# A change to a kernel

A Trainium2 kernel in raw Bass. Each change is traced through the code before it is run; then its result is given, and at the end why.

## The inputs

From the reference program:

~~~python
D_MODEL = 1024
BATCH = 1
SEQ = 256
DEPTH = 1
RET_HEADS = 4
RET_DK = 256
RET_DV = 512
RET_CHUNK = 128
RET_QK_W = RET_HEADS * RET_DK
RET_V_W = RET_HEADS * RET_DV
ATT_GROUPS = ((128, 1), (512, 4), (2048, 16))
N_ATT_GROUPS = len(ATT_GROUPS)
ATT_HEADS_PER_GROUP = 4
ATT_HEAD_DIM = 128
ATT_GROUP_W = ATT_HEADS_PER_GROUP * ATT_HEAD_DIM
N_ATT_HEADS = N_ATT_GROUPS * ATT_HEADS_PER_GROUP
REL_BUCKETS = 32
REL_MAX_DIST = 2048
D_FF = 4 * D_MODEL
N_BRANCHES = 2
RMS_EPS = 1e-6
GN_EPS = 1e-5
ROPE_BASE = 10000.0
IN_SIZES = ([RET_QK_W, RET_QK_W, RET_V_W, RET_V_W]
            + [ATT_GROUP_W] * (3 * N_ATT_GROUPS)
            + [D_MODEL] * N_BRANCHES)
IN_COLS = sum(IN_SIZES)
IN_OFFSETS = [sum(IN_SIZES[:i + 1]) for i in range(len(IN_SIZES) - 1)]
DEPTH_2 = 2
MLA_HEADS = 8
MLA_NOPE = 64
MLA_ROPE = 32
MLA_V = 64
MLA_Q_RANK = 256
MLA_KV_RANK = 128
Q_BLOCK = 128
POS_MAX_OFFSET = 4096
MLSTM_HEADS = 4
MLSTM_DH = 64
MLSTM_CHUNK = 64
M_INIT = -1e30
TOP_K = 2
def setup_inputs(seed=0):
    out = dict(first_inputs(seed))
    for name, value in second_inputs(seed + 1).items():
        if name != "x":
            out[name + "_2"] = value
    return out
def setup_inputs(seed=0):
    import zlib
    import numpy as np
    out = dict(_drawn_inputs(seed))
    spreads = {}
    factors = {'norm1_g': 3.435,
     'ret_gn_g': 5.767,
     'ret_gn_b': 5.675,
     'norm2_g': 2.747,
     'mla_q_norm_2': 8.0,
     'mla_kv_norm_2': 8.0,
     'mlstm_norm_2': 8.0,
     'ssd_conv_b_2': 8.0,
     'ssd_d_2': 8.0,
     'ssd_norm_2': 6.902,
     'router_group_b_2': 8.0,
     'router_expert_b_2': 7.161}
    for name, (base, spread) in spreads.items():
        noise = np.random.default_rng([zlib.crc32(name.encode()), seed]).standard_normal(out[name].shape)
        drawn = base * np.exp(spread * noise) if base else spread * noise
        out[name] = __import__('jax').numpy.asarray(drawn.astype(out[name].dtype))
    for name, factor in factors.items():
        out[name] = (out[name] * factor).astype(out[name].dtype)
    return out
~~~

## The kernel

This version passes the check below. Parts that the changes do not touch are left out, as marked.

~~~python
from contextlib import ExitStack
import concourse.bass as bass
import numpy as np
from concourse import mybir
F32 = mybir.dt.float32
F32R = mybir.dt.float32r
I32 = mybir.dt.int32
ALU = mybir.AluOpType
ACT = mybir.ActivationFunctionType
AX = mybir.AxisListType
P = 128
S = 256
TOK = S // P
D = 1024
KC = D // P
NT = 512
RH, RDK, RDV = 4, 256, 512
# ... lines 18 to 20 left out
BUCKETS, MAX_DIST = 32, 2048
FF_TILES = 4096 // NT
LAYERS = 2
# ... lines 24 to 32 left out
ALPHA = (2 * LAYERS) ** 0.25
ROW_B, ROW_LO = 32, 64
# ... lines 35 to 78 left out
UNITS = U_LAYERS + LAYERS * L_UNITS
# ... lines 80 to 100 left out
R_FINAL = R_NORM2 + TOK
R_LAYERS = R_FINAL + 1
LR = 7
# ... lines 104 to 108 left out
HALVES = 2
# ... lines 110 to 113 left out
for _n, _w in (("ln1_g", D), ("ln1_b", D), ("ln2_g", D), ("ln2_b", D), ("q_norm", 256), ("kv_norm", 128),
# ... lines 115 to 121 left out
IN2 = {"cq": 0, "ckv": 256, "kr": 384, "mg": 416, "dt": 432, "xbc": 512, "z": 1280,
       "mq": 1536, "mk": 1792, "mv": 2048, "mo": 2304}
# ... lines 124 to 143 left out
def program(nc, A):
    ctx = ExitStack()
    with ctx:
# ... lines 147 to 162 left out
        x_sb = sb("x_sb", [P, TOK, D])
# ... lines 164 to 172 left out
        G = pb("G", [P, 2, NT])
        AC = pb("AC", [P, 4, NT])
        T = pb("T", [P, 2, NT])
        AC_tok = AC[:, :, :].rearrange("p (t c) n -> p t (c n)", t=TOK)
# ... lines 177 to 189 left out
        x_ready = sem("x_ready")
# ... lines 191 to 208 left out
        sumsq_ready = sem("sumsq_ready")
# ... lines 210 to 340 left out
        var = [sm[:, 16 + t:17 + t] for t in range(TOK)]
        ccol, csil = sm[:, 0:8], sm[:, 8:16]
        ssq = sm[:, 200:204]
# ... lines 344 to 362 left out
        row2 = {n: mod[:, a:b] for n, (a, b) in ROW2.items()}
# ... lines 364 to 406 left out
        mv = sm[:, 304:336].rearrange("p (k n) -> p k n", n=2)
# ... lines 408 to 446 left out
        def _(sp):
            def piece(at, s):
                src = A["w_stream"][at] if isinstance(at, int) else A["w_stream"][bass.ds(at, 1), :, :].rearrange("o p n -> p (o n)")
                sp.dma_start(w_raw[:, s * PIECE:(s + 1) * PIECE, :].rearrange("p u n -> p (u n)"), src).then_inc(raw_landed[s], 16)
# ... lines 451 to 459 left out
            for s in range(n_ring):
# ... lines 461 to 464 left out
                if s == 1:
                    sp.dma_start(x_sb[:, :, :], A["x"].rearrange("b (t p) d -> p (b t) d", p=P)).then_inc(x_loaded, 16)
# ... lines 467 to 509 left out
            def expert_piece(at, s):
                src = A["w_expert"][bass.ds(at, 1), :, :].rearrange("o p n -> p (o n)")
                sp.dma_start(w_raw[:, s * PIECE:(s + 1) * PIECE, :].rearrange("p u n -> p (u n)"), src).then_inc(raw_landed[s], 16)
            for l in range(LAYERS):
# ... lines 514 to 532 left out
            for t in range(TOK):
                for b in range(HALVES):
                    cols = slice(b * NT, (b + 1) * NT)
                    sp.wait_ge(x_ready, HALVES * (LAYERS * TOK + t) + b + 1)
                    sp.dma_start(A["out"][0, t * P:(t + 1) * P, cols], x_sb[:, t, cols]).then_inc(out_stored, 16)
            sp.wait_ge(out_stored, 16 * TOK * HALVES)
        @block.gpsimd
        def _(pool):
            pool.memset(mod[:, 2 * D:], 0.0).then_inc(mod_cleared_b, 1)
            def lo(n, k, width):
                raw = raw_slot(n + k) if isinstance(n, int) else k % RAW
                pool.wait_ge(hi_ready, n + (k + 1))
                for a in range(0, UNIT, width):
                    cols = slice(a, a + width)
                    i = pool.tensor_tensor(w_lo[:, k % SLOTS, cols], w_raw[:, raw, cols],
                                           w_hi[:, k % SLOTS, cols].bitcast(F32), ALU.subtract)
# ... lines 549 to 573 left out
            for l in range(LAYERS):
# ... lines 575 to 589 left out
                pool.tensor_tensor(w_hi[:, s, ROUTER:2 * ROUTER], w_raw[:, raw_slot(n + L_ROUTER), SCALED:SCALED + ROUTER],
                                   w_hi[:, s, 0:ROUTER].bitcast(F32), ALU.subtract).then_inc(lo_ready, 1)
        @block.scalar
        def _(act):
            def hi(n, k):
# ... lines 595 to 600 left out
                if isinstance(n, int) and n >= U_LAYERS and (n + k - U_LAYERS) % L_UNITS == L_ROUTER:
                    act.wait_ge(router_scaled, (n + k - U_LAYERS) // L_UNITS + 1)
                    act.activation(w_hi[:, k % SLOTS, 0:ROUTER], w_raw[:, raw, SCALED:SCALED + ROUTER], ACT.Copy).then_inc(hi_ready, 1)
                else:
                    act.activation(w_hi[:, k % SLOTS, :], w_raw[:, raw, :], ACT.Copy).then_inc(hi_ready, 1)
# ... lines 606 to 608 left out
            def turn_hi(n, dst, c0, nch, free=None):
                for t in range(TOK):
# ... lines 611 to 613 left out
                    act.activation(dst[:, c0:c0 + nch, t * P:(t + 1) * P],
                                   T[:, t, 0:nch * P].rearrange("p (c n) -> p c n", n=P), ACT.Copy).then_inc(t_hi, 1)
# ... lines 616 to 628 left out
            def square(at, t, c):
                act.wait_ge(res_ready, at + HALVES * t + c + 1)
                act.activation(h_sb[:, t, c * NT:(c + 1) * NT], x_sb[:, t, c * NT:(c + 1) * NT], ACT.Square,
                               accum_out=ssq[:, HALVES * t + c:HALVES * t + c + 1]).then_inc(sumsq_ready, 1)
            def turn_hi_x(n, t, amid=None):
                for b in range(2):
# ... lines 635 to 637 left out
                    act.activation(xT_hi[:, 4 * b:4 * b + 4, t * P:(t + 1) * P],
                                   T[:, b, :].rearrange("p (c n) -> p c n", n=P), ACT.Copy).then_inc(t_hi, 1)
# ... lines 640 to 648 left out
            def mod_rows(i):
                act.wait_ge(mod_sum, i + 1)
                v = ADA_ORDER[i]
                act.activation(mod[:, v * D:(v + 1) * D].rearrange("p (b n) -> p b n", b=2), G[:, :, :], ACT.Copy).then_inc(mod_out, 1)
# ... lines 653 to 658 left out
            for h in range(N_AH):
                act.wait_ge(bias_row, h + 1)
                act.activation(bias_vec[:, h, :], row_banks[h % len(row_banks)], ACT.Copy).then_inc(bias_rows_out, 1)
            act.wait_ge(x_loaded, 16)
            for t in range(TOK):
                i = act.activation(h_sb[:, t, :], x_sb[:, t, :], ACT.Square, accum_out=sm[:, 16 + t:17 + t])
            i.then_inc(sumsq_ready, 1)
            root(0, sm[:, 16:18])
            def half_rows(c, shift, scale):
                act.wait_ge(scale_sum, c + 1)
                act.activation(mod1[:, c, 1, :], scale, ACT.Copy).then_inc(scale_out, 1)
                act.wait_ge(mod_sum, c + 1)
                act.activation(mod1[:, c, 0, :], shift, ACT.Copy).then_inc(mod_out, 1)
            def turned_half(c):
                for t in range(TOK):
                    act.wait_ge(t_ready, T_H1 + HALVES * c + t + 1)
                    act.activation(xT_hi[:, 4 * c:4 * c + 4, t * P:(t + 1) * P],
                                   turn_bank(c, t).rearrange("p (c n) -> p c n", n=P), ACT.Copy).then_inc(t_hi, 1)
# ... lines 677 to 685 left out
            for j in range(1, N_RET_IN + 1):
                early = 1 if 7 <= j < 7 + RH else 0
                copies = [(q, tk) for q in turned_at.get(j, ()) for tk in range(TOK)]
                def turned(q, tk):
                    act.wait_ge(rqk_ready, 2 * q + tk + 1)
                    act.activation(qkT[:, 4 * q:4 * (q + 1), tk * P:(tk + 1) * P],
                                   T[:, tk, :].rearrange("p (c n) -> p c n", n=P), ACT.Copy).then_inc(rqk_out, 1)
# ... lines 693 to 704 left out
                if 6 <= j < 6 + RH:
                    h = j - 6
                    act.wait_ge(ro_ready, h + 1)
                    act.activation(tile(h), AC[:, 2:4, :], ACT.Copy).then_inc(ro_out, 1)
# ... lines 709 to 715 left out
            def load_bias(q):
# ... lines 717 to 720 left out
                for t, (c0, n) in enumerate(((0, P), (P, S))):
                    a = S - 1 - t * P
                    src = flat[:, a:a + P * (2 * S - 1)].rearrange("h (p n) -> p h n", n=2 * S - 1)[:, :, 0:n]
                    act.dma_start(rel[g][:, :, c0:c0 + n], src).then_inc(rel_loaded[g], 16)
# ... lines 725 to 727 left out
            for p in range(-UP, N_POS):
                if p < N_POS - 1:
                    his(POS0 + p + SLOTS, POS0 + p + SLOTS + 1)
                if turn_at(p):
# ... lines 732 to 734 left out
                    act.activation(aqkT[g % 2][:, 4 * qk:4 * qk + 4, tk * P:(tk + 1) * P],
                                   T[:, n % 2, :].rearrange("p (c n) -> p c n", n=P), ACT.Copy).then_inc(aqk_out, 1)
                    n_turned += 1
                k = head_at(p, 1)
                if k is not None:
# ... lines 740 to 742 left out
                    act.activation(a_e[:, k % 2, 0:P], scr[:, k % 2, 0:P], ACT.Exp, bias=anm[:, 2 * k:2 * k + 1],
                                   accum_out=aden[:, 2 * k:2 * k + 1])
                    act.activation(a_e[:, k % 2, P:384], scr[:, k % 2, P:384], ACT.Exp, bias=anm[:, 2 * k + 1:2 * k + 2],
                                   accum_out=aden[:, 2 * k + 1:2 * k + 2]).then_inc(ae_ready, 1)
                k = head_at(p, 5)
                if k is not None:
                    g, h = k // AH, k % AH
                    act.wait_ge(ao_ready, k + 1)
                    act.activation(tile(3 * g)[:, :, h * ADH:(h + 1) * ADH],
                                   AC[:, 3, 0:256].rearrange("p (t n) -> p t n", t=TOK), ACT.Copy).then_inc(ao_out, 1)
# ... lines 753 to 764 left out
            def mods_and_root(q):
# ... lines 766 to 769 left out
                if q == 4:
                    square(0, 0, 0)
                    square(0, 0, 1)
                    root(R_NORM2, var[0])
# ... lines 774 to 777 left out
            root(R_NORM2 + 1, var[1])
# ... lines 779 to 783 left out
            act.dma_start(row2["ln2_g"], A["norm_f_g"].partition_broadcast(P)).then_inc(normf_loaded, 16)
# ... lines 785 to 800 left out
            act.activation(alpha_i[:, :], ident[:, :], ACT.Copy, scale=ALPHA)
# ... lines 802 to 808 left out
            root(R_FINAL, var[0])
            for l in range(LAYERS):
                n = l * L_UNITS + U_LAYERS
                t = l * LT + T_LAYERS
                r = l * LR + R_LAYERS
# ... lines 814 to 821 left out
                root(r, var[1])
# ... lines 823 to 825 left out
                act.wait_ge(x_ready, HALVES * (l * TOK + TOK))
# ... lines 827 to 830 left out
                for tk in range(TOK):
                    act.activation(HB[:, tk, 0:256], P2[:, tk, 0:256], ACT.Square, accum_out=sm[:, 200 + tk:201 + tk])
                    i = act.activation(HB[:, tk, 256:384], P2[:, tk, 256:384], ACT.Square, accum_out=sm[:, 202 + tk:203 + tk])
# ... lines 834 to 838 left out
                act.activation(ea, row2["a_log"], ACT.Exp).then_inc(sp_exp, 1)
# ... lines 840 to 842 left out
                for tk in range(TOK):
                    act.wait_ge(unit_used, done(n + L_UQ))
                    kv = (G if tk == 0 else T)[:, :, :].rearrange("p c (h d) -> p (c h) d", d=NOPE + MV)
                    act.activation(KF[:, tk, :].rearrange("p (h d) -> p h d", d=QD)[:, :, 0:NOPE], kv[:, :, 0:NOPE], ACT.Copy)
                    act.activation(V2[:, tk, :].rearrange("p (h d) -> p h d", d=MV), kv[:, :, NOPE:], ACT.Copy).then_inc(kv_out, 1)
                his(L_REST + 2, L_REST + SLOTS, n)
                def turned(m):
                    qk, tk, hg = m // 4, m // 2 % 2, m % 2
                    act.wait_ge(mqkT_ready, l * 8 + m + 1)
                    act.activation((mqT, mkT)[qk][0:QD, 4 * hg:4 * hg + 4, tk * P:(tk + 1) * P],
                                   T[0:QD, m % 2, :].rearrange("p (c n) -> p c n", n=P), ACT.Copy).then_inc(mqkT_out, 1)
                def to_xpad(m):
                    act.wait_ge(sx_T, l * 3 + m + 1)
                    if m < 2:
                        dst, src = xpad[:, 0:4, 2 + m * P:2 + (m + 1) * P], T[:, m, :].rearrange("p (c n) -> p c n", n=P)
                    else:
                        dst, src = xpad[:, 4:6, 2:2 + S], T[:, 0, :].rearrange("p (c n) -> p c n", n=S)
                    act.activation(dst, src, ACT.Copy).then_inc(sx_out, 1)
                def mla_eT(h):
# ... lines 862 to 864 left out
                    act.activation(meT[:, h % 2, :], T[:, h % 2, :], ACT.Copy).then_inc(meT_out, 1)
                def lqk_copies():
                    for tk in range(TOK):
                        act.wait_ge(lqk_T, l * TOK + tk + 1)
                        for c in range(4):
                            i = act.activation(lqkT[c][:, tk * P:(tk + 1) * P], AC[:, tk, c * P:(c + 1) * P], ACT.Copy)
                        i.then_inc(lqk_out, 1)
                for p in range(N_POS2 + 1):
# ... lines 873 to 876 left out
                    if 0 <= h < MH:
# ... lines 878 to 880 left out
                        for tk in range(TOK):
                            i = act.activation(me[:, h % 2, tk, :], AC[:, 2, tk * S:(tk + 1) * S], ACT.Exp, scale=QD ** -0.5,
                                               bias=mnm[:, 2 * h + tk:2 * h + tk + 1], accum_out=mden[:, 2 * h + tk:2 * h + tk + 1])
# ... lines 884 to 895 left out
                    if p == 5:
                        to_xpad(2)
                        act.wait_ge(rows_T, l + 1)
                        act.activation(mrow, T[:, 1, 0:S], ACT.Copy).then_inc(rows_out, 1)
                    if p == 7:
                        act.activation(masks_r, masks, ACT.Copy)
                        act.activation(sel_r, sel, ACT.Copy)
                        act.activation(ident_r, ident[:, :], ACT.Copy)
                    if p == 6:
                        act.wait_ge(pad_ready, l + 1)
                        act.wait_ge(sx_out, l * 3 + 3)
                        for c in range(XBC_CH):
                            i = act.activation(xc[:, c, :], xpad[:, c, 0:S], ACT.Copy, scale=cv_w[:, c, 0:1])
                        i.then_inc(tap_out, 1)
                    if p == 8:
                        act.wait_ge(unit_used, n + done(L_REST + 2 * UP))
                        act.activation(P2[:, :, 3 * NT:4 * NT], AC[:, 0:2, :], ACT.Copy).then_inc(g_free, 1)
# ... lines 913 to 915 left out
                for c in range(XBC_CH):
                    act.activation(xc[:, c, :], xc[:, c, :], ACT.Silu, bias=cv_b[:, c:c + 1])
                act.activation(P2[:, :, IN2["z"]:IN2["z"] + 256], P2[:, :, IN2["z"]:IN2["z"] + 256], ACT.Silu).then_inc(conv_act, 1)
                act.wait_ge(scan_done, l + 1)
                act.activation(rowT[0:ROW_LO], mrow[0:ROW_LO], ACT.Copy).then_inc(row_hi, 1)
                mla_eT(MH - 1)
                def lstm_weights(h):
                    for j in (2 * h, 2 * h + 1):
# ... lines 924 to 927 left out
                        for st, a, b in spans(d):
                            i = act.activation(lw[:, j % 4, st, a:b], AC[:, d, st * S + a:st * S + b], ACT.Exp,
                                               bias=rows_p[:, st, ROW_B * d + h:ROW_B * d + h + 1])
# ... lines 931 to 933 left out
                act.activation(XT, T[:, 0, :].rearrange("p (t n) -> p t n", t=TOK), ACT.Copy).then_inc(sxt_out, 1)
                for g in range(SG):
                    act.wait_ge(scb_ready, l * SG + g + 1)
                    act.activation(cbs[g], T[:, 1 - g, :], ACT.Copy).then_inc(scb_out, 1)
                def lstm_out(h):
                    act.wait_ge(lnum_ready, l * LH + h + 1)
                    act.activation(lnum[:, h, :, :, :], G[:, 0, 0:4 * (LDH + 1)].rearrange("p (t d n) -> p t d n", t=TOK, d=2), ACT.Copy).then_inc(lnum_out, 1)
                for h in range(LH):
                    if h >= 1:
                        lstm_weights(h)
                    for j in (2 * h, 2 * h + 1):
# ... lines 945 to 949 left out
                        for st, a, b in spans(d):
                            i = act.activation(sw[:, j % 4, st, a:b], (AC[:, 2, :], T[:, 1, :])[d][:, st * S + a:st * S + b], ACT.Exp,
                                               bias=ncs[:, st * 8 + c:st * 8 + c + 1])
                        i.then_inc(sexp_ready, 1)
                    if h == 0:
                        act.wait_ge(lfl_in, l + 1)
                        act.activation(lfloor, lfloor, ACT.Exp, scale=-1.0).then_inc(lfl_out, 1)
# ... lines 957 to 961 left out
                def gate_and_roots(q):
# ... lines 963 to 969 left out
                    if q == 3:
                        root(r + 4, var[0])
                down_his(n, L_OUT, t + LT_OUT, 4, gate_and_roots, L_MOE, 1)
                for tk in range(TOK):
                    if tk:
                        root(r + 4 + tk, var[tk])
                    turn_hi_x(t + (LT_X2 + 2 * tk), tk)
                    act.wait_ge(x2_ready, HALVES * (l * TOK + (tk + 1)))
                    act.activation(xk_hi[:, tk, :], x_sb[:, tk, :], ACT.Copy).then_inc(xk_ready, 1)
                def gathered(q):
                    act.wait_ge(t_ready, t + (LT_MOE + q + 1))
                    for c in (2 * q, 2 * q + 1):
                        cols = AC[:, q, c % 2 * S:(c % 2 + 1) * S]
                        act.activation(cols, cols, ACT.Identity, bias=bias_col[:, c:c + 1], scale=gain_col[:, c:c + 1])
                    act.drain()
                    act.activation(xg_hi[:, 2 * q:2 * q + 2, :], AC[:, q, :].rearrange("p (c n) -> p c n", n=S), ACT.Copy).then_inc(t_hi, 1)
# ... lines 986 to 994 left out
                his(L_MOE + UP, L_MOE + 2 * UP - 1, n)
                def visit_silu(v):
                    if v == 0:
                        act.wait_ge(bank_up, l + 1)
                        act.activation(ffn_a[:, 0, :], G[:, 0, 0:DE], ACT.Silu).then_inc(bank_silu, 1)
                        act.wait_ge(unit_used, n + done(L_MOE + UP))
                        act.activation(ffn_a[:, 1, :], G[:, 1, 0:DE], ACT.Silu).then_inc(act_out, 1)
                        return
                    act.wait_ge(unit_used, n + done(L_MOE + UP + 6 * v - 2))
                    b = visit_banks(v)
                    if len(b) == 2:
                        act.activation(ffn_a, G[:, :, 0:DE], ACT.Silu).then_inc(act_out, 1)
                    else:
                        act.activation(ffn_a[:, b[0], :], G[:, b[0], 0:DE], ACT.Silu).then_inc(act_out, 1)
                def visit_y_hi(v):
                    m = len(visit_tiles(v)) * 2 * P
                    act.wait_ge(t_ready, t + (LT_VISIT + v + 1))
                    act.activation(yT_hi[:, 0:m // P, 0:P], T[:, v % 2, 0:m].rearrange("p (c n) -> p c n", n=P), ACT.Copy).then_inc(t_hi, 1)
                def out_hi(i):
                    if i == 0:
                        act.wait_ge(unit_used, n + done(down_unit(LAST_VISIT[i], 2)))
                    for b in range(2):
                        if i == 1:
                            act.wait_ge(out_half, l * 2 + b + 1)
                        act.activation(xg_hi[:, 4 * b:4 * b + 4, i * P:(i + 1) * P], y_bank(i, b), ACT.Copy).then_inc(my_hi, 1)
                visit_silu(0)
                his(L_MOE + 2 * UP - 1, L_MOE + 2 * UP, n)
                for v in range(VISITS):
                    k = L_MOE + UP + 6 * v
                    if v + 1 < VISITS:
                        his(k + 4, k + 5, n)
                    visit_y_hi(v)
                    if v == 0:
                        act.activation(hotT, T[:, 1, :].rearrange("p (g n) -> p g n", g=2), ACT.Copy)
                    if v + 1 < VISITS:
                        his(k + 5, k + 7, n)
                        visit_silu(v + 1)
                        his(k + 7, k + 10 if v + 2 < VISITS else k + 8, n)
                    if v == LAST_VISIT[0]:
                        out_hi(0)
                out_hi(1)
                warm_root()
                if l + 1 < LAYERS:
                    his(L_UNITS, L_UNITS + SLOTS - 1, n)
                if l + 1 < LAYERS:
                    root(r + 6, var[0])
            def row_sum(c):
                act.wait_ge(acc_ready, (LAYERS - 1) * LACC + (ACC_LAYERS + 3 + HALVES + c + 1))
                act.activation(G[:, c, :], AC[:, HALVES + c, :], ACT.Copy, accum_out=ssq[:, c:c + 1])
            mean = mv[:, 1, 0:1]
            row_sum(0)
            root(R_LAYERS + LAYERS * LR - 1, var[0])
            row_sum(1)
            act.drain()
            act.activation(ssq[:, 2:3], ssq[:, 1:2], ACT.Copy, scale=1.0 / D)
# ... lines 1050 to 1059 stand in the diff
        @block.tensor
        def _(pe):
            def mm3(out, xh, xl, wh, wl, start, stop):
                pe.matmul(out, xh, wh, start=start, stop=False)
                pe.matmul(out, xh, wl, start=False, stop=False)
                return pe.matmul(out, xl, wh, start=False, stop=stop)
            def low_half(n, k):
                if not isinstance(n, int) or n + k >= U_JOINED:
                    pe.wait_ge(lo_ready, n + (k + 1))
                elif k in DVE_LO:
                    pe.wait_ge(lo_dve, of_dve(k + 1))
                else:
                    pe.wait_ge(lo_ready, k + 1 - of_dve(k))
            def up_unit(n, k, u, banks):
                low_half(n, k + u)
                s = (k + u) % SLOTS
                for t in range(TOK):
                    for j in range(2):
                        c, w = 2 * u + j, slice(j * NT, (j + 1) * NT)
                        i = mm3(banks[:, t, :], xT_hi[:, c, t * P:(t + 1) * P], xT_lo[:, c, t * P:(t + 1) * P],
                                w_hi[:, s, w], w_lo[:, s, w], c == 0, c == KC - 1)
                i.then_inc(unit_used, 1)
            def up(n, k, banks):
                for u in range(UP):
                    up_unit(n, k, u, banks)
            def up_tile(n, k, u, t, banks, amid=None):
                if t == 0:
                    pe.wait_ge(lo_ready, n + (k + u + 1))
                s = (k + u) % SLOTS
                for j in range(2):
                    if j == 1 and amid:
                        amid()
                    c, w = 2 * u + j, slice(j * NT, (j + 1) * NT)
                    i = mm3(banks[:, t, :], xT_hi[:, c, t * P:(t + 1) * P], xT_lo[:, c, t * P:(t + 1) * P],
                            w_hi[:, s, w], w_lo[:, s, w], c == 0, c == KC - 1)
                if t == TOK - 1:
                    i.then_inc(unit_used, 1)
            def keep_busy(out, count):
                for k in range(count):
                    pe.matmul(out[:, 0:P], ident[:, :], ident[:, :], start=True, stop=True)
            def turn_x(n, t, src, ready, at, busy=(0, 0)):
                for b in range(2):
                    if not (isinstance(n, int) and n + b < 2):
                        pe.wait_ge(t_lo, n + b - 1)
                    keep_busy(T[:, b, :], busy[b])
                    pe.wait_ge(ready, at + b + 1)
                    for c in range(4):
                        i = pe.transpose(T[:, b, c * P:(c + 1) * P], src[:, t, b * NT + c * P:b * NT + (c + 1) * P], ident[:, :])
                    i.then_inc(t_ready, 1)
            def up_normed(n, k, banks, tn, src, ready, at, turned=None, busy=(0, 0), late=0):
                def half(t, u):
                    if u % (UP // HALVES) == 0:
                        pe.wait_ge(t_lo, tn + 2 * t + u // (UP // HALVES) + 1)
                turn_x(tn, 0, src, ready, at, busy)
                if turned:
                    turned()
                for u in range(UP):
                    if u == UP - 1:
                        turn_x(tn + 2, 1, src, ready, at + HALVES)
                        keep_busy(AC[:, 0, :], late)
                    half(0, u)
                    up_tile(n, k, u, 0, banks)
                for u in range(UP):
                    half(1, u)
# ... lines 1124 to 1164 left out
            def turn(n, src, nch):
                for t in range(TOK):
                    if not (isinstance(n, int) and n < TOK):
                        pe.wait_ge(t_lo, n + t - 1)
                    for c in range(nch):
                        i = pe.transpose(T[:, t, c * P:(c + 1) * P], src[:, t, c * P:(c + 1) * P], ident[:, :])
                    i.then_inc(t_ready, 1)
            def down_pairs(n, k, t, src, pairs, before=None, tail=True, tail4=None):
                for q in range(pairs + 1):
                    if q < pairs:
                        if before:
                            before(q)
                        turn(t + 2 * q, src(q), 2)
# ... lines 1178 to 1216 left out
            def half_chunk(s, shift, scale):
                pe.wait_ge(half_landed[s // PIECE], 16 * PIECE)
                for v, out in ((1, scale), (0, shift)):
                    pe.matmul(out, csil[:, s:s + 1].to_broadcast([P, P]), half_home[s][:, v * NT:(v + 1) * NT], start=s == ADA_PE[0], stop=False)
            def half_sums(c, shift, scale):
                pe.wait_ge(ada_summed, c + 1)
                for v, out, done_sem in ((1, scale, scale_sum), (0, shift, mod_sum)):
# ... lines 1224 to 1399 left out
            for l in range(LAYERS):
# ... lines 1401 to 1403 left out
                up_normed(n, L_IN, G, tb + LT_X, x_sb, x_ready, HALVES * l * TOK, None, ((7, 0), (10, 0))[l], (5, 0)[l])
# ... lines 1405 to 1512 left out
                for p in range(N_POS2 + 3):
# ... lines 1514 to 1521 left out
                    elif p < N_POS2 + 2:
                        half = p - (N_POS2 - 2)
                        up_tile(n, L_REST + N_POS2 - UP, UP - 2 + half // TOK, half % TOK, G)
# ... lines 1525 to 1640 left out
                down_pairs(n, L_OUT, tb + LT_OUT, lambda q: HB[:, :, q * 256:(q + 1) * 256], 4, heads_wait,
                           tail4=lambda: turn_x(tb + LT_X2, 0, x_sb, x2_ready, HALVES * l * TOK))
# ... lines 1643 to 1662 left out
                turn_x(tb + (LT_X2 + 2), 1, x_sb, x2_ready, HALVES * (l * TOK + 1))
# ... lines 1664 to 1748 left out
                def add_rows(t, c):
                    if l == LAYERS - 1:
                        pe.matmul(AC[:, 2 * t + c, :], alpha_i[:, :], x_sb[:, t, c * NT:(c + 1) * NT], start=False, stop=False)
# ... lines 1752 to 1777 left out
        def _(dve):
            dep = dve.drain
            def lo(n, dst_hi, dst_lo, c0, nch):
                for t in range(TOK):
                    dve.wait_ge(t_hi, n + t + 1)
                    s = slice(t * P, (t + 1) * P)
                    dve.tensor_tensor(dst_lo[:, c0:c0 + nch, s], T[:, t, 0:nch * P].rearrange("p (c n) -> p c n", n=P),
                                      dst_hi[:, c0:c0 + nch, s].bitcast(F32), ALU.subtract).then_inc(t_lo, 1)
            def unit_lo(n, k):
                dve.wait_ge(hi_ready, n + (k + 1))
                dve.tensor_tensor(w_lo[:, k % SLOTS, :], w_raw[:, k % RAW, :], w_hi[:, k % SLOTS, :].bitcast(F32), ALU.subtract).then_inc(lo_ready, 1)
            def lo_x_half(n, t, b):
                dve.wait_ge(t_hi, n + b + 1)
                chunks, s = slice(4 * b, 4 * b + 4), slice(t * P, (t + 1) * P)
                dve.tensor_tensor(xT_lo[:, chunks, s], T[:, b, :].rearrange("p (c n) -> p c n", n=P),
                                  xT_hi[:, chunks, s].bitcast(F32), ALU.subtract).then_inc(t_lo, 1)
# ... lines 1794 to 1799 left out
            def rstd(n, ap, scale, eps, meanwhile=None):
                dep()
                dve.tensor_scalar(ap, ap, scale, eps, ALU.mult, ALU.add).then_inc(var_ready, 1)
# ... lines 1803 to 1807 left out
            def half(c):
                return slice(c * NT, (c + 1) * NT)
            def stats_half(t, c, src=x_sb):
                dep()
                dve.bn_stats(bst[:, 2 * t + c, :], src[:, t, half(c)])
            def aggregate(t):
                dep()
                dve.bn_aggr(mv[:, t, :], bst[:, 2 * t:2 * t + 2, :])
                dep()
            def rms_var(at, t):
                dve.wait_ge(sumsq_ready, at + HALVES * (t + 1))
                dve.tensor_tensor(var[t], ssq[:, HALVES * t:HALVES * t + 1], ssq[:, HALVES * t + 1:HALVES * t + 2], ALU.add)
                dep()
                dve.tensor_scalar(var[t], var[t], 1.0 / D, 1e-6, ALU.mult, ALU.add).then_inc(var_ready, 1)
            def inverse_root(n, t):
                dve.wait_ge(std_ready, n + 1)
                dve.reciprocal(var[t], var[t])
                dep()
# ... lines 1826 to 1834 left out
            def scaled(t, c, A1, dst):
                dve.scalar_tensor_tensor(dst, x_sb[:, t, half(c)], var[t], A1[:, half(c)], ALU.mult, ALU.mult)
            def shifted(t, c, sh, src):
                dve.tensor_tensor(h_sb[:, t, half(c)], src, mod[:, sh * D + c * NT:sh * D + (c + 1) * NT], ALU.add).then_inc(h_ready, 1)
            def dve_lo(i):
                k = DVE_LO[i]
                dve.wait_ge(hi_ready, k + 1)
                dve.tensor_tensor(w_lo[:, k % SLOTS, :], w_raw[:, raw_slot(k), :], w_hi[:, k % SLOTS, :].bitcast(F32), ALU.subtract).then_inc(lo_dve, 1)
# ... lines 1843 to 1878 left out
            dve.tensor_tensor(tab_lo, tab, tab_hi.bitcast(F32), ALU.subtract).then_inc(tab_split, 1)
# ... lines 1880 to 1882 left out
            dve.wait_ge(sumsq_ready, 1)
            rstd(0, sm[:, 16:18], 1.0 / D, 1e-6)
            dve.wait_ge(norm1_loaded, 16)
            def first_normed(c):
                A1 = W[:, half(c)]
# ... lines 1888 to 1890 left out
                for t in range(TOK):
                    scaled(t, c, W[:, 0:D], h_sb[:, t, half(c)])
                dep()
                dve.wait_ge(mod_out, c + 1)
                for t in range(TOK):
                    dve.tensor_tensor(h_sb[:, t, half(c)], h_sb[:, t, half(c)], mod1[:, c, 0, :], ALU.add).then_inc(h_ready, 1)
                if c == 0:
                    dve_lo(0)
                for t in range(TOK):
                    dve.wait_ge(t_hi, T_H1 + TOK * c + t + 1)
                    chunks, s = slice(4 * c, 4 * c + 4), slice(t * P, (t + 1) * P)
                    dve.tensor_tensor(xT_lo[:, chunks, s], turn_bank(c, t).rearrange("p (c n) -> p c n", n=P),
                                      xT_hi[:, chunks, s].bitcast(F32), ALU.subtract).then_inc(t_lo, 1)
# ... lines 1904 to 1908 left out
            def rotate(j):
# ... lines 1910 to 1921 left out
                dve.tensor_tensor(x1, x1, t2, ALU.subtract)
# ... lines 1923 to 1931 left out
            def group_norm(h):
# ... lines 1933 to 1938 left out
                for k in ks:
                    dve.bn_aggr(mv[:, k, :], bst[:, k, :])
                dep()
                sd = sm[:, 32 + 2 * h:34 + 2 * h]
                dve.tensor_copy(sd, mv[:, 2 * h:2 * h + 2, 1])
                rstd(R_GN + h, sd, 1.0, 1e-5)
                for k in ks:
                    dve.tensor_scalar(o[:, k % 2, :], o[:, k % 2, :], mv[:, k, 0:1], sd[:, k % 2:k % 2 + 1], ALU.subtract, ALU.mult)
# ... lines 1947 to 2036 left out
            dve.tensor_tensor(adiff.rearrange("p (g n) -> p g n", g=3), amx.rearrange("p (g n) -> p g n", g=3),
                              aM.unsqueeze(1).to_broadcast([P, 3, 8]), ALU.subtract).then_inc(lse_diff, 1)
# ... lines 2039 to 2079 left out
            def gated_residual(g, t, c):
                tmp = AC_tok[:, t, half(c)]
                dve.tensor_tensor(tmp, tmp, mod[:, g * D + c * NT:g * D + (c + 1) * NT], ALU.mult)
                dep()
                dve.tensor_tensor(x_sb[:, t, half(c)], x_sb[:, t, half(c)], tmp, ALU.add).then_inc(res_ready, 1)
# ... lines 2085 to 2089 left out
            def scaled_and_shifted(t):
                for c in range(HALVES):
                    scaled(t, c, norm2_row, AC_tok[:, t, half(c)])
                    dep()
                    shifted(t, c, 3, AC_tok[:, t, half(c)])
# ... lines 2095 to 2097 left out
            inverse_root(R_NORM2, 0)
# ... lines 2099 to 2103 left out
            inverse_root(R_NORM2 + 1, 1)
# ... lines 2105 to 2110 left out
            def angles(quarter, dst):
# ... lines 2112 to 2118 left out
                dve.tensor_scalar(turns, turns, big, None, ALU.subtract)
# ... lines 2120 to 2148 left out
            def normed(n, t, g, b, out_sem, meanwhile=None, src=x_sb):
                if meanwhile:
                    meanwhile()
                for c in range(HALVES):
                    dve.scalar_tensor_tensor(AC_tok[:, t, half(c)], src[:, t, half(c)], mv[:, t, 0:1], row2[g][:, half(c)], ALU.subtract, ALU.mult)
                inverse_root(n, t)
                for c in range(HALVES):
                    dve.scalar_tensor_tensor(x_sb[:, t, half(c)], AC_tok[:, t, half(c)], var[t], row2[b][:, half(c)], ALU.mult, ALU.add).then_inc(out_sem, 1)
# ... lines 2157 to 2162 left out
            def final_scaled(t):
                for c in range(HALVES):
                    dve.scalar_tensor_tensor(x_sb[:, t, half(c)], x_sb[:, t, half(c)], var[t], row2["ln2_g"][:, half(c)], ALU.mult, ALU.mult).then_inc(x_ready, 1)
# ... lines 2166 to 2168 left out
            inverse_root(R_FINAL, 0)
# ... lines 2170 to 2174 left out
            inverse_root(R_LAYERS, 1)
            final_scaled(1)
            def residual(t, c):
                dve.scalar_tensor_tensor(x_sb[:, t, half(c)], x_sb[:, t, half(c)], ALPHA, AC_tok[:, t, half(c)], ALU.mult, ALU.add)
            def ln_var(t):
                aggregate(t)
                dve.tensor_scalar(var[t], mv[:, t, 1:2], 1.0, 1e-5, ALU.mult, ALU.add).then_inc(var_ready, 1)
            def rope(x1, x2, t1, t2, c, s):
# ... lines 2183 to 2188 left out
                dve.tensor_tensor(x1, x1, t2, ALU.subtract)
# ... lines 2190 to 2202 left out
            for l in range(LAYERS):
                n = l * L_UNITS + U_LAYERS
                tb = l * LT + T_LAYERS
                r = l * LR + R_LAYERS
                if l:
# ... lines 2208 to 2210 left out
                    normed(r, 1, "ln2_g", "ln2_b", x_ready)
# ... lines 2212 to 2218 left out
                dve.tensor_tensor(GT, P2[:, :, IN2["mg"]:IN2["mg"] + 24], wide(row2["gate_bias"]), ALU.add)
# ... lines 2220 to 2230 left out
                for t in range(TOK):
                    dve.scalar_tensor_tensor(P2[:, t, 0:256], P2[:, t, 0:256], sm[:, 200 + t:201 + t], row2["q_norm"], ALU.mult, ALU.mult)
                    i = dve.scalar_tensor_tensor(P2[:, t, 256:384], P2[:, t, 256:384], sm[:, 202 + t:203 + t], row2["kv_norm"], ALU.mult, ALU.mult)
# ... lines 2234 to 2241 left out
                for t in range(TOK):
                    i = dve.tensor_copy(Q[:, t, :], AC_tok[:, t, 0:MH * QD])
# ... lines 2244 to 2291 left out
                for d in range(2):
                    dve.tensor_tensor(rows_p[:, :, ROW_B * d:ROW_B * d + 4], GT[:, :, 8 * d:8 * d + 4], cs[:, :, 4 * d:4 * d + 4], ALU.subtract)
# ... lines 2294 to 2312 left out
                def running_max(q):
                    src, dst = scan[q % 2], scan[(q + 1) % 2]
                    for at, shift in ((0, -(2 ** q)), (ROW_B, 2 ** q)):
                        i = dve.tensor_tensor(dst[at:at + 4, P:P + S], src[at:at + 4, P:P + S], src[at:at + 4, P + shift:P + shift + S], ALU.max)
# ... lines 2317 to 2321 left out
                def row_low():
                    dve.wait_ge(row_hi, l + 1)
                    dve.tensor_tensor(rowT[ROW_LO:P], mrow[0:ROW_LO], rowT[0:ROW_LO].bitcast(F32), ALU.subtract).then_inc(row_ready, 1)
# ... lines 2325 to 2373 left out
                dve.tensor_tensor(ysh, xh, row2["d_skip"].unsqueeze(1).unsqueeze(3).to_broadcast([P, TOK, SH, SP_]), ALU.mult)
# ... lines 2375 to 2418 left out
                dve.tensor_tensor(cen2, cen2, wide(row2["mlstm_norm"]), ALU.mult)
# ... lines 2420 to 2435 left out
                dve.tensor_tensor(HB[:, :, 768:1024], ys, wide(row2["ssd_norm"]), ALU.mult).then_inc(heads_ready, 1)
                down_los(tb + LT_OUT, 2, 4)
                dve.wait_ge(router_bias, l + 1)
                dve.tensor_tensor(r_bias, G[:, 0, 0:ROUTER // KC], row2["router_b"], ALU.add)
# ... lines 2440 to 2443 left out
                def standard(t):
                    inverse_root(r + 4 + t, t)
                    for c in range(HALVES):
                        dve.tensor_scalar(x_sb[:, t, half(c)], x_sb[:, t, half(c)], mv[:, t, 0:1], var[t], ALU.subtract, ALU.mult).then_inc(x2_ready, 1)
# ... lines 2448 to 2457 left out
                def token_lo(t):
                    dve.wait_ge(xk_ready, l * TOK + (t + 1))
                    dve.tensor_tensor(xk_lo[:, t, :], x_sb[:, t, :], xk_hi[:, t, :].bitcast(F32), ALU.subtract)
# ... lines 2461 to 2510 left out
                dve.tensor_tensor(rt_e[:, :, 0:4], rlog[:, :, 0:4], r_m[:, :, 0:1].to_broadcast([P, TOK, 4]), ALU.subtract)
# ... lines 2512 to 2522 left out
                dve.tensor_tensor(rt_e[:, :, 4:5], r_m[:, :, 1:2], r_m[:, :, 0:1], ALU.subtract).then_inc(gexp_in, 1)
                dve.wait_ge(lo_ready, n + L_MOE)
                for q in range(UP):
                    dve.wait_ge(t_hi, tb + (LT_MOE + q + 1))
                    dve.tensor_tensor(xg_lo[:, 2 * q:2 * q + 2, :], AC[:, q, :].rearrange("p (c n) -> p c n", n=S),
                                      xg_hi[:, 2 * q:2 * q + 2, :].bitcast(F32), ALU.subtract).then_inc(t_lo, 1)
# ... lines 2529 to 2557 left out
                        if v == 0 and b == 1:
                            i.then_inc(bank_hidden, 1)
                            dve.wait_ge(act_out, l * VISITS + (FF_TILES + v + 1))
                        i = dve.scalar_tensor_tensor(moe_h[:, b, :], ffn_a[:, b, :], wslot[:, i_t, at:at + 1], G[:, b, DE:2 * DE], ALU.mult, ALU.mult)
                    i.then_inc(ffn_h, 1)
                def visit_y_lo(v):
                    m = len(visit_tiles(v)) * 2 * P
                    dve.wait_ge(t_hi, tb + (LT_VISIT + v + 1))
                    dve.tensor_tensor(yT_lo[:, 0:m // P, 0:P], T[:, v % 2, 0:m].rearrange("p (c n) -> p c n", n=P),
                                      yT_hi[:, 0:m // P, 0:P].bitcast(F32), ALU.subtract).then_inc(t_lo, 1)
                row_steps = [(t, name, c) for t in range(TOK) for name in ("ln1_g", "ln1_b") for c in range(HALVES)]
                def full_rows(v, at):
                    step = 3 * (v // EPG - 1) + at
                    if v % EPG == 0 and v and step < len(row_steps):
                        t, name, c = row_steps[step]
                        if step == 0:
                            dve.wait_ge(ln_rows_loaded, l * 16 + 16)
                        dep()
                        dve.tensor_tensor(x_sb[:, t, half(c)], x_sb[:, t, half(c)], row2[name][:, half(c)], (ALU.mult, ALU.add)[name == "ln1_b"])
                def out_lo(i):
                    for b in range(2):
                        dve.wait_ge(my_hi, l * 4 + (2 * i + b + 1))
                        dve.tensor_tensor(xg_lo[:, 4 * b:4 * b + 4, i * P:(i + 1) * P], y_bank(i, b),
                                          xg_hi[:, 4 * b:4 * b + 4, i * P:(i + 1) * P].bitcast(F32), ALU.subtract).then_inc(my_lo, 1)
                visit_hidden(0)
                unit_lo(n, L_MOE + 2 * UP - 1)
                for v in range(VISITS):
                    k = L_MOE + UP + 6 * v
                    if v + 1 < VISITS:
                        unit_lo(n, k + 4)
                    visit_y_lo(v)
                    if v + 1 < VISITS:
                        full_rows(v + 1, 0)
                        unit_lo(n, k + 5)
                        full_rows(v + 1, 1)
                        unit_lo(n, k + 6)
                        full_rows(v + 1, 2)
                        visit_hidden(v + 1)
                        for u in range(7, 10 if v + 2 < VISITS else 8):
                            unit_lo(n, k + u)
                    if v == LAST_VISIT[0]:
                        out_lo(0)
                out_lo(1)
                summed = x_sb if l + 1 < LAYERS else AC_tok
                for t in range(TOK):
                    for c in range(HALVES):
                        dve.wait_ge(acc_ready, l * LACC + (ACC_LAYERS + 3 + HALVES * t + c + 1))
                        if l + 1 < LAYERS:
                            residual(t, c)
                        if t == 0:
                            stats_half(0, c, summed)
                        elif l + 1 < LAYERS:
                            lo_x_half(tb + (LT + LT_X), 0, c)
                    if t == 0:
# ... lines 2612 to 2621 stand in the diff
def down_units(w):
    return w.reshape(-1, P, UNIT)
def padded(w, cols):
    return np.concatenate([w, np.zeros(w.shape[:-1] + (cols - w.shape[-1],), np.float32)], axis=-1)
def ffn_units(ups, downs):
    parts = [ups[0]]
    for e in range(len(ups)):
        if e + 1 < len(ups):
            parts.append(ups[e + 1])
        parts.append(downs[e])
    return parts
def weight_stream(a):
    w_in = up_units(a["w_in"][0])
    order = sorted(range(PRE * UP), key=lambda k: first_unit(k // UP, k % UP))
    w_in = np.concatenate([w_in[order], w_in[PRE * UP:]], axis=0)
    parts = [w_in[:U_RET_OUT], down_units(a["w_ret_out"][0]), w_in[U_RET_OUT:], down_units(a["w_att_out"][0]), down_units(a["w_o"][0])]
    ff1 = up_units(a["w_ff1"][0]).reshape(FF_TILES, UP, P, UNIT)
    ff2 = down_units(a["w_ff2"][0]).reshape(FF_TILES, 4, P, UNIT)
    parts += ffn_units(ff1, ff2)
    for l in range(LAYERS):
        w = a["w_in_2"][l]
        at, sizes = {}, (("cq", 256), ("ckv", 128), ("kr", 32), ("mq", 256), ("mk", 256), ("mv", 256), ("mo", 256),
                         ("mg", 16), ("z", 256), ("xbc", XBC), ("dt", 8))
        c = 0
        for name, n in sizes:
            at[name] = w[:, c:c + n]
            c += n
        first = padded(np.concatenate([at[k] for k in ("cq", "ckv", "kr", "mg", "dt")], axis=1), NT)
        rest = np.concatenate([at[k] for k in ("xbc", "z", "mq", "mk", "mv", "mo")], axis=1)
        tiles = up_units(np.concatenate([first, rest], axis=1))
        parts.append(tiles[:2 * UP])
        parts.append(a["mla_w_ukv_2"][l].reshape(1, P, UNIT))
        parts.append(padded(a["mla_w_uq_2"][l].reshape(2, P, MH * QD), UNIT))
        parts.append(tiles[2 * UP:])
        parts.append(down_units(a["w_out_2"][l]))
        we = a["router_expert_w_2"][l].transpose(1, 0, 2).reshape(D, EXPERTS)
        router = np.concatenate([a["router_group_w_2"][l], we], axis=1)
        affine = np.concatenate([a[k][l].reshape(KC, P).T for k in ("ln1_g_2", "ln1_b_2")], axis=1)
        router = np.concatenate([router.reshape(KC, P, -1).transpose(1, 0, 2).reshape(P, -1), affine], axis=1)
        parts.append(padded(router[None], UNIT))
    units = np.concatenate(parts, axis=0).reshape(-1, RAW, P, UNIT)
    ada = a["w_ada"][0].reshape(KC, P, N_ADA, D).transpose(2, 0, 1, 3)[list(ADA_ORDER)]
    halves = a["w_ada"][0].reshape(KC, P, N_ADA, HALVES, NT)[:, :, 0:2].transpose(3, 0, 1, 2, 4).reshape(HALVES, KC, P, D)
    ada = np.concatenate([halves, ada[2:]], axis=0)
    units, ada = units.reshape(-1, PIECE, P, UNIT), ada.reshape(-1, PIECE, P, D)
    first, n_first = 2 * RAW // PIECE, U_MIX // PIECE
    mixed = np.concatenate([units[:n_first].reshape(-1, RAW // PIECE - 1, PIECE, P, UNIT), ada[first:, None]], axis=1)
    units = np.concatenate([ada[:first], mixed.reshape(-1, PIECE, P, UNIT), units[n_first:]], axis=0)
    return by_piece(units)
def by_piece(units):
    return np.ascontiguousarray(units.reshape(-1, PIECE, P, UNIT).transpose(0, 2, 1, 3)).reshape(-1, P, PIECE * UNIT)
def expert_pieces(a):
    parts = []
    for l in range(LAYERS):
        both = np.concatenate([a["expert_w_gate_2"][l], a["expert_w_up_2"][l]], axis=2)
# ... lines 2677 to 2679 left out
def bucket_of(dist):
    exact = BUCKETS // 2
    d = np.maximum(dist, 1).astype(np.float32)
    scale = np.float32(np.log(MAX_DIST / exact))
    large = exact + (np.log(d / np.float32(exact)) / scale * np.float32(BUCKETS - exact)).astype(np.int32)
    return np.where(dist < exact, dist, np.minimum(large, BUCKETS - 1))
def shape_constants():
# ... lines 2687 to 2692 left out
    half = RDK // 2
    inv = f(10000.0) ** (-np.arange(half, dtype=f) / f(half))
    ang = np.arange(S, dtype=f)[:, None] * inv[None, :]
    by_p = lambda v: v.reshape(TOK, P, half).transpose(1, 0, 2).reshape(P, -1).astype(f)
# ... lines 2697 to 2719 left out
def kernel(**inputs):
# ... lines 2721 to 2732 left out
    for name, src in (("norm1_g", "norm1_g"), ("norm2_g", "norm2_g"), ("norm_f_g", "norm_f_g"), ("gn_g", "ret_gn_g"), ("gn_b", "ret_gn_b")):
        arrays[name] = a[src].reshape(-1)
    arrays["pos_col"] = a["positions_2"].reshape(TOK, P).T
    rows = [np.concatenate([a[n][l].reshape(-1) for n in
                            ("ln1_g_2", "ln1_b_2", "ln2_g_2", "ln2_b_2", "mla_q_norm_2", "mla_kv_norm_2", "mlstm_gate_bias_2",
                             "ssd_dt_bias_2", "ssd_a_log_2", "ssd_d_2", "ssd_norm_2", "mlstm_norm_2", "router_group_b_2",
                             "router_expert_b_2")]) for l in range(LAYERS)]
    arrays["rows2"] = np.stack(rows + rows[-1:])
    conv = [np.concatenate([a["ssd_conv_w_2"][l].T.reshape(XBC_CH, P, CONV).transpose(1, 0, 2).reshape(P, -1),
                            a["ssd_conv_b_2"][l].reshape(XBC_CH, P).T], axis=1) for l in range(LAYERS)]
# ... lines 2743 to 2745 left out
    A = {n: nc.dram_tensor(n, v.shape, mybir.dt.from_np(v.dtype), kind="ExternalInput").ap() for n, v in arrays.items()}
    A["rel_scratch"] = nc.dram_tensor("rel_scratch", (N_AH, P + 1, NT), F32, kind="Internal").ap()
    A["out"] = nc.dram_tensor("out", a["x"].shape, F32, kind="ExternalOutput").ap()
# ... lines 2749 to 2751 left out
~~~

## The check

Each version is built for the chip and then run in the instruction-level simulator with its race detector on. The run must end, and the outputs must be finite and agree with the reference within bounds. A version can fail by a data race, a semaphore race, a deadlock, NaN or inf, wrong values, a read of memory that it has not written, or a refusal by the build. The simulator fills memory that was never written with NaN and refuses most reads of bytes that still belong to an earlier tile.

## Change 1, to the kernel above

~~~diff
--- before.py
+++ after.py
@@ -1050,10 +1050,10 @@
             act.drain()
             act.activation(mean, ssq[:, 0:1], ACT.Identity, bias=ssq[:, 2:3], scale=1.0 / D)
             act.drain()
-            act.activation(ssq[:, 3:4], mean, ACT.Copy, scale=-1.0)
+            act.activation(ssq[:, 3:4], mean, ACT.Copy, scale=-1.0).then_inc(sumsq_ready, 1)
             act.drain()
             for c in range(HALVES):
-                i = act.activation(G[:, c, :], AC[:, HALVES + c, :], ACT.Square, bias=ssq[:, 3:4], accum_out=ssq[:, c:c + 1])
+                i = act.activation(G[:, c, :], G[:, c, :], ACT.Square, bias=ssq[:, 3:4], accum_out=ssq[:, c:c + 1])
             i.then_inc(sumsq_ready, 1)
             root(R_LAYERS + LAYERS * LR, var[1])
             act.wait_ge(rows_loaded, 32 * (LAYERS + 1))
@@ -2612,10 +2612,15 @@
                         ln_var(0)
                         normed(r + 6, 0, "ln2_g", "ln2_b", x_ready, src=summed)
             dve.wait_ge(sumsq_ready, 1 + 2 * HALVES * TOK + 1)
+            for c in range(HALVES):
+                dve.scalar_tensor_tensor(AC_tok[:, 1, half(c)], AC_tok[:, 1, half(c)], mv[:, 1, 0:1], row2["ln2_g"][:, half(c)], ALU.subtract, ALU.mult)
+            dve.wait_ge(sumsq_ready, 1 + 2 * HALVES * TOK + 2)
             dve.tensor_tensor(var[1], ssq[:, 0:1], ssq[:, 1:2], ALU.add)
             dep()
             dve.tensor_scalar(var[1], var[1], 1.0 / D, 1e-5, ALU.mult, ALU.add).then_inc(var_ready, 1)
-            normed(R_LAYERS + LAYERS * LR, 1, "ln2_g", "ln2_b", x_ready, src=AC_tok)
+            inverse_root(R_LAYERS + LAYERS * LR, 1)
+            for c in range(HALVES):
+                dve.scalar_tensor_tensor(x_sb[:, 1, half(c)], AC_tok[:, 1, half(c)], var[1], row2["ln2_b"][:, half(c)], ALU.mult, ALU.add).then_inc(x_ready, 1)
 def up_units(w):
     n = w.shape[1] // NT
     return w.reshape(UP, 2, P, n, NT).transpose(3, 0, 2, 1, 4).reshape(n * UP, P, UNIT)
~~~

### Trace

1. The diff, in order.
 - Hunk 1a: the ACT copy that writes `ssq[:, 3:4]` (minus the mean) gains an increment of `sumsq_ready`.
 - Hunk 1b: the two Square activations take their input from `G[:, c, :]` instead of `AC[:, HALVES + c, :]`; they still write `G[:, c, :]` and `ssq[:, c:c+1]`.
 - Hunk 2a: after the wait for 10, DVE subtracts `mv[:, 1, 0:1]` and multiplies by `ln2_g` in place on `AC_tok[:, 1, ...]`. A wait for 11 then guards the sum of squares.
 - Hunk 2b: the `normed` call is replaced by `inverse_root` and two writes of `x_sb[:, 1, ...]` that increment `x_ready`.

2. Counts of `sumsq_ready`. The first norm gives 1. Two rounds of `square`, each HALVES * TOK = 4, give 8, which makes 9 and agrees with the passing wait of 1 + 8 + 1 = 10 on the single tail increment. Now the `ssq[:, 3:4]` copy brings 10 and the second Square brings 11. Can the Square's increment satisfy the wait for 10 in place of the copy's? `act.drain()` stands between the copy and the Squares, so the value reaches 10 first, by the copy alone. The wait for 11 needs both. No later wait on this semaphore is printed after them.

3. Does G hold the right data for the Squares? `row_sum(c)` does `act.activation(G[:, c, :], AC[:, HALVES + c, :], ACT.Copy, accum_out=...)`, for c = 0 and 1. That is an fp32 copy of the same 512 columns, with no scale. After `row_sum(1)` come four `act.drain()` lines before the Squares, so both G banks are written. Square with bias -mean therefore gives the same numbers as from AC. Input and output cover identical elements, and `gathered` works in place on an AC bank the same way through Identity, element by element. The Trainium skill's page on PSUM lets ScalarE read and write 4-byte data there, so the operands are legal.

4. Can DVE's new early write to AC collide with ACT? `AC_tok` views AC as (t c), so t = 1 is banks AC[:, 2] and AC[:, 3]. ACT's last reads of these are the two `row_sum` copies. They precede the drains, which precede the copy that raises the count to 10. DVE starts only at 10. Afterwards ACT touches G, `ssq` and `var[1]`, none of them in AC. The PSUM page's collision rule concerns the same bank and quadrant; G and AC are separate tensors of whole 512-fp32 banks. The change of the Square's source is what frees AC for DVE.

5. Has PE finished with AC banks 2 and 3? The DVE loop waits `acc_ready` for t = 1, c = 0 and 1 even in the last layer, and `row_sum` waits for the same counts. `add_rows` feeds these same accumulators, so x_sb's t = 1 reads by PE are ordered too.

6. Is `mv[:, 1, 0:1]` ready at 10? `mean` is that address. It is written by the Identity activation, followed by `act.drain()`, then the incrementing copy. Its completion implies the mean has landed. DVE's `aggregate(0)` wrote `mv[:, 0, :]`, other columns.

7. Accumulators. `ssq[:, 0:1]` is read for the mean before the Square overwrites it; two drains separate them. DVE adds `ssq[:, 0:1]` and `ssq[:, 1:2]` only after 11. The increment sits on the second Square of a FIFO engine, exactly as formerly.

8. DVE's own hazards. The in-place products are followed by the `var[1]` add, `dep()`, the `tensor_scalar`, then `inverse_root`, which waits for `std_ready`, takes the reciprocal and calls `dep()`. Its rows end with that drain in the printed part, so `AC_tok` and `var[1]` are settled before the last products. These are the same operands that `normed` used: one PSUM tensor, an SBUF row, a `[P, 1]` scalar.

9. Progress. ACT's chain to 10 needs `var_ready` for var[0], given by `ln_var(0)`, then runs on. `root(R_LAYERS + LAYERS * LR, var[1])` needs the `var_ready` that DVE gives after 11, and 11 does not depend on DVE's new products. `inverse_root` uses the same index, and `x_ready` rises twice as before. No cycle appears.

10. Weighing. No fault was found. The riskiest access is DVE's in-place write of AC banks 2 and 3 while ACT squares; it is closed by the Square reading `G[:, c, :]` and by the increment placed after the drained mean. The forecast is a pass.

Verdict before the run: it passes the check (chance of passing: 93 in 100).

### Result

The version passed the check. It also gave the right result on a Trainium2 chip.

## Why change 1 passed

A near version failed with a data race:

~~~text
PsumBankConflict: PSUM bank conflict (core 0): Activation READ(AC) and the earlier DVE WRITE(AC) both use PSUM bank 4, partitions 0-31, and nothing orders them: the earlier instruction is DVE instruction #1353 and engine Activation is only synchronized with DVE instructions through #1347.
[cut]
~~~

From that version to this one:

~~~diff
--- before.py
+++ after.py
@@ -1054,5 +1054,5 @@
             act.drain()
             for c in range(HALVES):
-                i = act.activation(G[:, c, :], AC[:, HALVES + c, :], ACT.Square, bias=ssq[:, 3:4], accum_out=ssq[:, c:c + 1])
+                i = act.activation(G[:, c, :], G[:, c, :], ACT.Square, bias=ssq[:, 3:4], accum_out=ssq[:, c:c + 1])
             i.then_inc(sumsq_ready, 1)
             root(R_LAYERS + LAYERS * LR, var[1])
~~~

The riskiest place is AC while both engines work at the tail. DVE, released at the first of the two tail increments of `sumsq_ready` (the count of 10), writes `AC_tok[:, 1, half(c)]`, which under the `(t c)` view is `AC[:, 2]` and `AC[:, 3]`. At that time ACT can still be in its Square loop. The version holds because the Squares read `G[:, c, :]`, which `row_sum(c)` filled with an unscaled fp32 copy of those AC banks. ACT's last AC reads are those two copies; drains and the increment on the `ssq[:, 3:4]` copy come after them, and DVE waits for that increment.

The near version differs in this one line: its Squares read `AC[:, HALVES + c, :]`. Its message names an Activation read of AC against an earlier DVE write of AC in one bank, with nothing ordering them. The pair is that Square, the only line that differs, and one of the new in-place products, since no wait on DVE stands between the increment and the Squares.

The deciding rule comes from the message and from the Trainium skill's PSUM page: two engines must not touch one bank and quadrant unordered. Even apart from the bank rule, the Square could have read overwritten values; not run to a value.

The trace in hindsight. Step 4 decided it: it named the Square's new source as what frees AC for DVE, which the near version's message confirms. Step 2's count holds: 1 + 8 + 1 = 10, then 11. Step 6's "`mean` is that address" agrees with `mean = mv[:, 1, 0:1]`. Step 8 assumes what follows the `dep()` in `inverse_root`, where lines are left out; step 2 likewise limits itself to printed waits, and step 5 relies on `add_rows`, only partly printed. The pass settles these doubts for the simulator, and the correct chip result agrees.

To carry over. When an increment is moved earlier so that another engine may overwrite a PSUM buffer in place, check that every later instruction on the signalling engine that nothing orders against the overwrite keeps off that buffer's banks and quadrants, as the Squares here do by reading the copy in G.
